# A change to a kernel

A Trainium2 kernel in raw Bass. Each change is traced through the code before it is run; then its result is given, and at the end why.

## The inputs

From the reference program:

~~~python
D_MODEL = 1024
BATCH = 1
SEQ = 2048
DEPTH = 1
CTX_LEN = 256
GRID_W = 64
EXPAND = 2
MIX_WIDTH = EXPAND * D_MODEL
HGRN_WIDTH = MIX_WIDTH // 2
FOURIER_WIDTH = MIX_WIDTH - HGRN_WIDTH
HGRN_HEAD_DIM = 128
HGRN_HEADS = HGRN_WIDTH // HGRN_HEAD_DIM
FOURIER_GROUPS = 4
FOURIER_GROUP_DIM = FOURIER_WIDTH // FOURIER_GROUPS
IN_WIDTH = 5 * HGRN_WIDTH + 2 * FOURIER_WIDTH
CHUNK = 32
POS_BASE = 10000.0
EPS = 1e-6
F_MIN = 1e-6
kernel_name = "hybrid_hgrn2_fnet_prefix"
F32 = jnp.float32
_drawn_inputs = setup_inputs
def setup_inputs(seed: int = 0) -> dict:
    key = jax.random.key(seed)
    ks = jax.random.split(key, 14)
    d = D_MODEL
    nrm = lambda k, s: jax.random.normal(k, s, dtype=F32)
    return {
        "x": nrm(ks[0], (BATCH, SEQ, d)),
        "c": nrm(ks[1], (BATCH, d)),
        "ctx": nrm(ks[2], (BATCH, CTX_LEN, d)),
        "c_ctx": nrm(ks[3], (d,)),
        "norm_w": 1.0 + 0.02 * nrm(ks[4], (DEPTH, d)),
        "w_ada": 0.5 * d ** -0.5 * nrm(ks[5], (DEPTH, d, 3 * d)),
        "b_ada": 0.01 * nrm(ks[6], (DEPTH, 3 * d)),
        "w_in": d ** -0.5 * nrm(ks[7], (DEPTH, d, IN_WIDTH)),
        "lower_bounds": 1.0 + 0.1 * nrm(ks[8], (2, DEPTH, HGRN_WIDTH)),
        "hgrn_norm_w": 1.0 + 0.02 * nrm(ks[9], (DEPTH, HGRN_WIDTH)),
        "w_fourier": FOURIER_GROUP_DIM ** -0.5 * nrm(ks[10], (DEPTH, FOURIER_GROUPS, FOURIER_GROUP_DIM, FOURIER_GROUP_DIM)),
        "b_fourier": 0.01 * nrm(ks[11], (DEPTH, FOURIER_WIDTH)),
        "w_out": MIX_WIDTH ** -0.5 * nrm(ks[12], (DEPTH, MIX_WIDTH, d)),
        "final_norm_w": 1.0 + 0.02 * nrm(ks[13], (d,)),
    }
def setup_inputs(seed=0):
    import zlib
    import numpy as np
    out = dict(_drawn_inputs(seed))
    spreads = {}
    factors = {'ctx': 51.148,
     'c_ctx': 64.0,
     'norm_w': 8.0,
     'b_ada': 8.0,
     'hgrn_norm_w': 27.864,
     'b_fourier': 51.017,
     'final_norm_w': 7.815}
    for name, (base, spread) in spreads.items():
        noise = np.random.default_rng([zlib.crc32(name.encode()), seed]).standard_normal(out[name].shape)
        drawn = base * np.exp(spread * noise) if base else spread * noise
        out[name] = __import__('jax').numpy.asarray(drawn.astype(out[name].dtype))
    for name, factor in factors.items():
        out[name] = (out[name] * factor).astype(out[name].dtype)
    return out
~~~

## The kernel

This version passes the check below. Parts that the changes do not touch are left out, as marked.

~~~python
from contextlib import ExitStack
from dataclasses import dataclass
import concourse.bass as bass
import numpy as np
from concourse import mybir
from concourse.alu_op_type import AluOpType as ALU
F32 = mybir.dt.float32
F32R = mybir.dt.float32r
U8 = mybir.dt.uint8
ACT = mybir.ActivationFunctionType
AX = mybir.AxisListType
P = 128
D = 1024
SEQ = 2048
CTX = 256
GRID_W = 64
KT = D // P
HEADS = 8
HG = HEADS * P
FG = 4
FC = 256
FW = FG * FC
MIX = HG + FW
NT = SEQ // P
GRP = 512
NG = SEQ // GRP
TPG = GRP // P
EPS = 1e-6
F_MIN = 1e-6
COL_I, COL_ZF, COL_ZB, COL_Q, COL_GA, COL_U, COL_GF = (HG * 0, HG, 2 * HG, 3 * HG, 4 * HG, 5 * HG, 5 * HG + FW)
DMA = 16
def mm3(nc, out, st_hi, st_lo, mv_hi, mv_lo, start, stop):
    nc.tensor.matmul(out, st_hi, mv_hi, start=start, stop=False)
    nc.tensor.matmul(out, st_hi, mv_lo, start=False, stop=False)
    return nc.tensor.matmul(out, st_lo, mv_hi, start=False, stop=stop)
def wait_count(engine, sem, n):
    if n > 0:
        engine.wait_ge(sem, n)
def row_on_all(ap_1d, n):
    return ap_1d.rearrange("(o n) -> o n", o=1).to_broadcast([P, n])
class Room:
    def __init__(self, nc, stage):
        self.nc, self.stage, self.stack, self.sems = nc, stage, ExitStack(), []
    def __enter__(self):
        return self
    def __exit__(self, failed, *a):
        self.stack.close()
    def clear(self, pool, but=()):
        kept = [s.num for s in but]
        for s in self.sems:
            if s.num not in kept:
                pool.sem_clear(s)
    def sb(self, name, shape, dt=F32):
        return self.stack.enter_context(self.nc.sbuf_tensor(f"{self.stage}_{name}", shape, dt))
    def at(self, name, shape, offset, dt=F32):
        return self.nc.alloc_sbuf_tensor_at(f"{self.stage}_{name}", shape, dt, offset=offset)
    def slab(self, name, size):
        self.sb(name, [P, size], U8)
        return self.nc.sbuf_base - size
    def ps(self, name, shape=(P, GRP), dt=F32):
        return self.stack.enter_context(self.nc.psum_tensor(f"{self.stage}_{name}", list(shape), dt))
    def sem(self, name):
        s = self.stack.enter_context(self.nc.semaphore(f"{self.stage}_{name}"))
        self.sems.append(s)
        return s
PIECES = {
    "query": (COL_Q, ACT.Silu, 1.0),
    "key_f": (COL_ZF, ACT.Sigmoid, -1.0),
    "key_b": (COL_ZB, ACT.Sigmoid, -1.0),
    "gate_f": (COL_GF, ACT.Silu, 1.0),
    "wave": (COL_U, ACT.Copy, 1.0),
}
OF_NEXT = ("query", "key_f", "key_b")
OF_THIS = ("gate_f", "wave")
W = 256
H_GROUP = KT * GRP * 4
N_BLOCKS = HG // W
KB = 1024
WORK = 78 * KB
HALF_LINE = 64
@dataclass
class Handover:
    z_done: object
    sig_done: object
    key_t_copied: object
    s_done: object
    s_copied: object
    s_out: object
    gate_row_done: object
    gate_added: object
    gate_out: object
    product: object
    evacuated: object
    stored: list
    masks_in: object
# ... lines 96 to 100 left out
def front(nc, block, r, work, bank, x_rows, ctx_rows, w_ada, w_in, conds, b_ada, b_ada_cols, norm_w_cols, bounds_cols, row_codes, col_code, masks_in,
          ident, masks, one_minus_lb, h_base, h_hi, h_lo, states, value_rows, gate_rows_a, pieces, gate_row):
# ... lines 103 to 105 left out
    HC = KT * CTX * 4
# ... lines 107 to 126 left out
    hc_base = work + 60 * KB
    hc_hi, hc_lo = r.at("hc_hi", [P, KT, CTX], hc_base, F32R), r.at("hc_lo", [P, KT, CTX], hc_base + HC, F32R)
    raw = r.at("raw", [P, KT, W], work)
    hi = [r.at("hi0", [P, KT, W], work + 8192, F32R), r.at("hi1", [P, KT, W], work + 28672, F32R)]
    lo = [r.at("lo0", [P, KT, W], work + 16384, F32R), r.at("lo1", [P, KT, W], work + 36864, F32R)]
    out = [r.at(f"out{i}", [P, 2, W], work + 24576 + 2048 * i) for i in range(2)]
    rows_sc = [r.at(f"rows_sc{i}", [2, GRP], work + at) for i, at in enumerate((24576, 26624, 57344, 59392))]
    stage0 = [r.at(f"stage{b}", [P, D], work + 28672 + 4096 * b) for b in range(4)]
    TMP = 3
    tmp = [r.at(f"tmp{i}", [P, GRP], work + 45056 + 2048 * i) for i in range(TMP)]
    col = r.at("col", [P, H], work + 51200)
    junk = r.at("junk", [P, D], work + 53248)
    v_ctx = r.at("v_ctx", [P, CT, HG], work + 45056)
    key = r.at("key", [P, 2, CTX], work + 53248)
    gate = r.at("gate", [P, 2, CTX], work + 55296)
    key_t = r.at("key_t", [P, 2, CT, P], work + 57344)
    state = r.at("state", [P, 2, P], work + 59392)
    little = work + 76 * KB
# ... lines 145 to 160 left out
    ps_row = [bank[i][0:2, :] for i in range(4)]
    ps_vec = bank[0][:, 0:4 * KT].rearrange("p (m s) -> p m s", s=2)
    ps_gate, ps_z = bank[5], bank[4][:].rearrange("p (d t) -> p d t", d=2)
    ps_kt = bank[6][:].rearrange("p (d t k) -> p d t k", d=2, t=CT)
    ps_s = bank[7][:, 0:2 * P].rearrange("p (d e) -> p d e", d=2)
# ... lines 166 to 180 left out
    w_view = w_in[0].rearrange("(k p) n -> p k n", p=P)
# ... lines 182 to 186 left out
    @block.gpsimd
    def _(pool):
        pool.memset(ident[:], 0.0).then_inc(cleared, 1)
        pool.wait_ge(cleared, 1)
        pool.affine_select(out=ident[:], in_=ident[:], compare_op=ALU.not_equal, fill=1.0, base=0,
                           pattern=[[-1, P]], channel_multiplier=1).then_inc(ident_done, 1)
    @block.sync
# ... lines 194 to 259 left out
    @block.vector
    def _(v):
# ... lines 262 to 270 left out
        def split_rows(g):
            for k in range(KT):
                e = g * KT + k
                v.wait_ge(modulated, e + 1)
                nc.vector.tensor_copy(h_hi[g][:, k, :], tmp[e % TMP][:]).then_inc(split_hi, 1)
                v.wait_ge(split_hi, e + 1)
                nc.vector.tensor_tensor(h_lo[g][:, k, :], tmp[e % TMP][:], h_hi[g][:, k, :].bitcast(F32),
# ... lines 278 to 294 left out
        def weigh(h):
# ... lines 296 to 298 left out
            for d in range(2):
                last = nc.vector.tensor_scalar(key[:, d, :], key[:, d, :], one_minus_lb[:, d, h:h + 1], None, ALU.mult)
            last.then_inc(key_done, 1)
            v.wait_ge(key_done, m + 1)
            nc.vector.tensor_scalar(gate[:], key[:], -1.0, 1.0, ALU.mult, ALU.add).then_inc(gate_raw, 1)
# ... lines 304 to 310 left out
            nc.vector.tensor_tensor(key[:, 0, 0:CTX - 1], key[:, 0, 0:CTX - 1], gate[:, 0, 1:CTX], ALU.mult)
            nc.vector.tensor_tensor(key[:, 1, 1:CTX], key[:, 1, 1:CTX], gate[:, 1, 0:CTX - 1], ALU.mult).then_inc(weighed, 1)
# ... lines 313 to 327 left out
        nc.vector.tensor_scalar(one_minus_lb[:], lb_inv[:], -1.0, 1.0, ALU.mult, ALU.add).then_inc(lb_done, 1)
# ... lines 329 to 397 left out
    @block.scalar
    def _(act):
# ... lines 400 to 411 left out
        def modulate_rows(g):
            for k in range(KT):
# ... lines 414 to 416 left out
                nc.scalar.activation(tmp[e % TMP][:], bank[4 + e % 4][:], ACT.Identity, scale=mod_mul[:, k, 0:1],
                                     bias=mod_add[:, k, 0:1]).then_inc(modulated, 1)
        def modulate_context():
            for k in range(KT):
# ... lines 421 to 424 left out
                nc.scalar.activation(tmp[e % TMP][:, 0:CTX], bank[4 + f % 4][:, at:at + CTX], ACT.Identity,
                                     scale=mod_mul[:, k, 1:2], bias=mod_add[:, k, 1:2]).then_inc(modulated, 1)
        def evacuate_rows(kind, n, f):
# ... lines 428 to 431 left out
            nc.scalar.activation(out[o][:], bank[n_fill % 4][:].rearrange("p (u w) -> p u w", u=2), FUNC[kind]).then_inc(evacuated, 1)
            act.wait_ge(evacuated, n_fill + 1)
            act.dma_start(token_rows[kind][:, 2 * f:2 * f + 2, n * W:(n + 1) * W], out[o][:]).then_inc(stored[o], DMA)
        def evacuate_context_value(n):
            n_fill = fill_of(0, n, KT)
            act.wait_ge(product, n_fill + 1)
            nc.scalar.activation(v_ctx[:, :, n * W:(n + 1) * W], bank[n_fill % 4][:].rearrange("p (u w) -> p u w", u=2),
                                 ACT.Copy).then_inc(evacuated, 1)
        def evacuate_first(name, unit):
# ... lines 441 to 445 left out
            nc.scalar.activation(flat, bank[n_fill % 4][:], PIECES[name][1], scale=PIECES[name][2]).then_inc(evacuated, 1)
            act.wait_ge(evacuated, n_fill + 1)
            act.dma_start(pieces[name][0:P, group * GRP:(group + 1) * GRP], flat).then_inc(stored[o], DMA)
        def leave_z(h):
# ... lines 450 to 452 left out
            nc.scalar.activation(key[:], ps_z, ACT.Sigmoid, scale=-1.0).then_inc(sig_done, 1)
# ... lines 454 to 471 left out
        act.dma_start(masks[:], masks_in).then_inc(masks_in_sem, DMA)
# ... lines 473 to 534 left out
        for unit in range(2 * NG, 3 * NG):
            evacuate_first("query", unit)
        for f in range(KT):
            evacuate_rows(1, NB - 1, f)
    @block.tensor
    def _(pe):
        def turn_rows(g):
            for k in range(KT):
                e = g * KT + k
                wait_count(pe, modulated, e - 3)
                for u in range(TPG):
# ... lines 546 to 548 left out
                    last = nc.tensor.transpose(bank[4 + e % 4][:, u * P:(u + 1) * P], xs[t][:, k * P:(k + 1) * P], ident[:])
                last.then_inc(turned, 1)
        def turn_context():
            pe.wait_ge(normed, TILES)
            for f in range(KT // 2):
                pe.wait_ge(modulated, T_FILLS + f - 3)
                for half in range(2):
                    k = 2 * f + half
                    for u in range(CT):
                        at = half * CTX + u * P
                        last = nc.tensor.transpose(bank[4 + f % 4][:, at:at + P], xs[NT + u][:, k * P:(k + 1) * P], ident[:])
                last.then_inc(turned, 1)
        def rows_fill(kind, n, f):
# ... lines 562 to 568 left out
            for u in range(2):
                t = 2 * f + u
                at = slice(t % TPG * P, (t % TPG + 1) * P) if f < KT else slice(u * P, (u + 1) * P)
                a_hi, a_lo = (h_hi[t // TPG], h_lo[t // TPG]) if f < KT else (hc_hi, hc_lo)
                for k in range(KT):
                    if kind == 0 and n == 0 and f < KT and u == 0:
                        pe.wait_ge(split_done, f // 2 * KT + k + 1)
                    last = mm3(nc, bank[n_fill % 4][:, u * W:(u + 1) * W], a_hi[:, k, at], a_lo[:, k, at],
# ... lines 577 to 588 left out
        def turn_key(h):
# ... lines 590 to 592 left out
            for d in range(2):
                for t in range(CT):
                    last = nc.tensor.transpose(ps_kt[:, d, t, :], key[:, d, t * P:(t + 1) * P], ident[:])
# ... lines 596 to 612 left out
        def first_unit(p, at, unit):
# ... lines 614 to 617 left out
            for k in range(KT):
                last = mm3(nc, bank[n_fill % 4][:], hi[b][:, k, at:at + P], lo[b][:, k, at:at + P], h_hi[group][:, k, :],
                           h_lo[group][:, k, :], k == 0, k == KT - 1)
# ... lines 621 to 627 left out
        def turn_shift_and_scale(i):
            pe.wait_ge(rows_copied, i + 1)
            for m in range(4 * i, 4 * i + 4):
                last = nc.tensor.transpose(ps_vec[:, m, :], rows_sc[i][:, (m - 4 * i) * P:(m - 4 * i + 1) * P], ident[0:2, 0:2])
# ... lines 632 to 695 left out
MASKED = 3
def score_masks():
    s, t = np.arange(P)[:, None], np.arange(P)[None, :]
    masks = np.zeros((P, 2, MASKED, P), np.uint8)
    for d in range(2):
        a, b = (s, t) if d == 0 else (P - 1 - s, P - 1 - t)
        masks[:, d, 0] = (a // BASE == b // BASE) & (a <= b)
        masks[:, d, 1] = (b // BASE % 2 == 1) & (a // BASE == b // BASE - 1)
        masks[:, d, MASKED - 1] = a // 16 < b // 16
    return masks
# ... lines 706 to 719 left out
def heads(nc, block, r, front_room, work, bank, handed, w_in, one_minus_lb, ident, masks, h_hi, h_lo, states, value_rows, scratch, o_rows):
# ... lines 721 to 723 left out
    PARTS = [slice(at, at + 32) for at in range(0, P, 32)]
# ... lines 725 to 732 left out
    HC, VALUES, QUERY_W, RAW, GATE_W, OUT_ROWS, LITTLE = (work + i * KB for i in (60, 44, 28, 0, 8, 24, 76))
# ... lines 734 to 742 left out
    query = [[piece(f"query{d}{b}", at + d * row) for b, at in enumerate((VALUES + 6 * row, RAW))] for d in range(2)]
    key = [[piece(f"key{d}{b}", at + d * row) for b, at in enumerate((HC + 6 * row, RAW + 2 * row))] for d in range(2)]
    value = [[tiles(f"value{d}{b}", at + d * row) for b, at in enumerate((VALUES, GATE_W + 4 * row))] for d in range(2)]
# ... lines 746 to 751 left out
    score = [tiles(f"score{d}", at) for d, at in enumerate((GATE_W + 7 * row, LITTLE))]
    o = [tiles(f"o{d}", OUT_ROWS + d * row) for d in range(2)]
    ps_proj = bank[4:6]
    by_tile = [b[:].rearrange("p (t n) -> p t n", n=P) for b in bank]
# ... lines 756 to 772 left out
    w_view = w_in[0].rearrange("(k p) n -> p k n", p=P)
# ... lines 774 to 792 left out
        at = 2 * GRP // BASE - 2 * GRP // b
        return total[d][:, at:at + GRP // b]
    def halves_at(h, g, slot):
        return sum(map(len, SLOTS_OF[h][:g])) + SLOTS_OF[h][g].index(slot) if slot in SLOTS_OF[h][g] else None
    def next_step(h, g):
        return (h, g + 1) if g < NG - 1 else (h + 1, 0)
    @block.gpsimd
    def _(pool):
        def turn(h, first=0):
            for j, (name, head) in list(enumerate(PIECES_OF[h]))[first:]:
                wait_count(pool, lo_done, FIRST_PIECE[h] + j)
                pool.dma_start(raw[:], w_view[:, :, bass.ds(PIECES[name][0] + head * P, P)]).then_inc(w_here, DMA)
        pool.wait_ge(handed.z_done, HEADS)
        name, head = PIECES_OF[0][0]
        pool.dma_start(raw[:], w_view[:, :, bass.ds(PIECES[name][0] + head * P, P)]).then_inc(w_here, DMA)
        pool.wait_ge(handed.product, handed.first_fills)
        for d in range(2):
            pool.memset(first_half[d][:], 0.0).then_inc(near_cleared, 1)
        pool.wait_ge(handed.product, handed.all_fills)
        pool.wait_ge(handed.gate_out, N_BLOCKS * DMA)
        for d in range(2):
            pool.memset(score[d][:], 0.0).then_inc(score_cleared, 1)
        turn(0, first=1)
        for h in range(1, HEADS - 1):
            turn(h)
            if h == 2:
                for d in range(2):
                    pool.wait_ge(product[d], PROD * NG * h)
                    pool.wait_ge(o_stored[d], NG * h * DMA)
                front_room.clear(pool)
        turn(HEADS - 1)
    @block.sync
    def _(sp):
        def start_state(h):
            for d in range(2):
                wait_count(sp, chained[d], CHAIN * NG * h)
                sp.dma_start(state[d][:, TPG, :], states[d][bass.ds(h * P, P), :]).then_inc(start_here[d], DMA)
        def load(h, g, parts=("key", "value", "query")):
            for d in range(2):
                t = group_of(d, g) * GRP
                sem, b = loaded[d][g % 2], g % 2
                if "key" in parts:
                    sp.dma_start(key[d][b][:], scratch[key_names[d]][bass.ds(h * P, P), t:t + GRP]).then_inc(sem, DMA)
                if "value" in parts:
                    sp.dma_start(value[d][b][:], value_rows[t:t + GRP, bass.ds(h * P, P)].rearrange("(t p) n -> p t n", p=P)
                                 ).then_inc(sem, DMA)
                if "query" in parts:
                    sp.dma_start(query[d][b][:], scratch["query"][bass.ds(h * P, P), t:t + GRP]).then_inc(sem, DMA)
        def first_loads():
            for o_stage in range(2):
                sp.wait_ge(handed.stored[o_stage], handed.keys_stored)
            sp.wait_ge(handed.z_done, HEADS)
            sp.wait_ge(handed.s_done, HEADS)
            load(0, 0, ("key", "value"))
            for o_stage in range(2):
                sp.wait_ge(handed.stored[o_stage], handed.queries_stored)
            sp.wait_ge(handed.s_out, HEADS * 2 * DMA)
            load(0, 0, ("query",))
            sp.wait_ge(handed.product, handed.first_fills)
            start_state(0)
            sp.wait_ge(handed.gate_row_done, N_BLOCKS)
            load(0, 1, ("key", "query"))
            sp.wait_ge(handed.product, handed.all_fills)
            load(0, 1, ("value",))
            for o_stage in range(2):
                sp.wait_ge(handed.stored[o_stage], handed.all_stored)
            sp.wait_ge(handed.gate_out, N_BLOCKS * DMA)
        def turn(h, last):
            if h:
                start_state(h)
            for g in range(0 if h else 1, NG):
                if g == NG - 1 and last:
                    break
                for d in range(2):
                    wait_count(sp, product[d], PROD * (NG * h + g))
                if g < NG - 1:
                    load(h, g + 1)
                else:
                    for b in range(2):
                        wait_count(sp, proj_stored[b], (FIRST_UNIT[h] // 2 + 6) * DMA)
                    load(h + 1, 0)
        first_loads()
        for h in range(HEADS - 1):
            turn(h, False)
        turn(HEADS - 1, True)
    @block.tensor
    def _(pe):
        def project_half(h, g, slot):
            n = halves_at(h, g, slot)
            if n is None:
                return
            unit, half = n // 2, n % 2
            j, group = unit // NG, unit % NG
            b = PIECE_SLOT[j]
            if group == 0 and half == 0:
                wait_count(pe, lo_done, FIRST_PIECE[h] + j + 1)
            if half == 0:
                if unit < 2:
                    wait_count(pe, proj_copied, FIRST_UNIT[h])
                else:
                    wait_count(pe, proj_copied, FIRST_UNIT[h] + unit - 1)
            for k in range(half * KT // 2, (half + 1) * KT // 2):
                done = mm3(nc, ps_proj[unit % 2][:], hi[b][:, k, :], lo[b][:, k, :],
                           h_hi[group][:, k, :], h_lo[group][:, k, :],
                           k == 0, k == KT - 1)
            if half == 1:
                done.then_inc(proj_done, 1)
        def tile(ap, t):
            return ap[:, t * P:(t + 1) * P]
        def step(h, g, last):
            n, b = NG * h + g, g % 2
            project_half(h, g, 0)
            for d in range(2):
                wait_count(pe, loaded[d][b], (2 * h + g // 2 + 1) * LOADS * DMA)
                wait_count(pe, operand[d], OPS * n + 1)
                for t in range(TPG):
                    for part in PARTS:
                        for half, keys in enumerate((first_half[d], key[d][b])):
                            done = nc.tensor.matmul(half_block(ps[d][0][part, t, part], d, half), tile(keys, t)[:, part],
                                                    half_block(tile(query[d][b], t)[:, part], d, half), start=True, stop=True)
                done.then_inc(product[d], 1)
            project_half(h, g, 1)
            project_half(h, g, 2)
            if n == 0:
                pe.wait_ge(handed.evacuated, handed.all_fills)
            for i in range(2):
                for d in range(2):
# ... lines 920 to 924 left out
                    for t in range(TPG):
                        for part in PARTS:
                            done = nc.tensor.matmul(meeting(ps[d][BANK_OF[i]][part, t, part], d, LEVELS[i]), tile(key[d][b], t)[:, part],
                                                    meeting(tile(query[d][b], t)[:, part], d, LEVELS[i]), start=True, stop=True)
                    done.then_inc(product[d], 1)
                project_half(h, g, 3 + i)
            for i, size in ((2, 32), (3, 64)):
                for d in range(2):
                    wait_count(pe, operand[d], OPS * n + 2 + i)
                for t in range(TPG):
                    for pair in range(P // (2 * size)):
                        for d in range(2):
                            s, q = (2 * pair, 2 * pair + 1) if d == 0 else (2 * pair + 1, 2 * pair)
                            s, q = slice(s * size, (s + 1) * size), slice(q * size, (q + 1) * size)
                            done = nc.tensor.matmul(ps[d][2][s, t, q], tile(key[d][b], t)[:, s], tile(query[d][b], t)[:, q],
# ... lines 940 to 944 left out
            for d in range(2):
                wait_count(pe, operand[d], OPS * n + OPS)
                wait_count(pe, copied[d], MASKED * n + 1)
                for t in range(TPG):
                    done = nc.tensor.transpose(ps[d][0][:, t, :], tile(key[d][b], t), ident[:])
                done.then_inc(product[d], 1)
            project_half(h, g, 8)
            for d in range(2):
                wait_count(pe, key_t_copied[d], n + 1)
                wait_count(pe, copied[d], MASKED * n + 2)
                for t in range(TPG):
                    done = nc.tensor.matmul(ps[d][1][:, t, :], key_t[d][:, t, :], value[d][b][:, t, :], start=True, stop=True)
                done.then_inc(product[d], 1)
            project_half(h, g, 9)
            for d in range(2):
                wait_count(pe, copied[d], MASKED * n + MASKED)
                wait_count(pe, chained[d], CHAIN * n + TPG)
                for t in range(TPG):
                    before = t if d == 0 else TPG - 1 - t
                    nc.tensor.matmul(ps[d][2][:, t, :], score[d][:, t, :], value[d][b][:, t, :], start=True, stop=False)
                    done = nc.tensor.matmul(ps[d][2][:, t, :], tile(query[d][b], t), state[d][:, before, :], start=False, stop=True)
                done.then_inc(product[d], 1)
        pe.wait_ge(handed.sig_done, HEADS)
        pe.wait_ge(handed.gate_added, N_BLOCKS)
        pe.wait_ge(handed.key_t_copied, HEADS)
        pe.wait_ge(handed.s_copied, HEADS)
# ... lines 971 to 975 left out
    @block.scalar
    def _(act):
# ... lines 978 to 1002 left out
        def step(h, g, last):
# ... lines 1004 to 1012 left out
            for d in range(2):
                wait_count(act, product[d], PROD * n + OUT)
                wait_count(act, o_stored[d], n * DMA)
                if n == 0:
                    for sem in handed.stored:
                        act.wait_ge(sem, handed.all_stored)
# ... lines 1019 to 1030 left out
    @block.vector
    def _(v):
# ... lines 1033 to 1042 left out
        def copy_scores(d, c, bank):
            dst, mask, src = score[d][:], masks[:, d, c:c + 1, :], ps[d][bank][:]
# ... lines 1045 to 1047 left out
        def prepare(h, g, part):
            n, b = NG * h + g, g % 2
            for d in range(2):
                if part == 0:
                    wait_count(v, loaded[d][b], (2 * h + g // 2 + 1) * LOADS * DMA)
                    nc.vector.tensor_scalar(key[d][b][:], key[d][b][:], one_minus_lb[:, d, bass.ds(h, 1)], None,
                                            ALU.mult).then_inc(gated[d], 1)
                elif part == 1:
                    wait_count(v, gated[d], GATED * n + 1)
                    nc.vector.tensor_scalar(gate[d][:], key[d][b][:], -1.0, 1.0, ALU.mult, ALU.add).then_inc(gated[d], 1)
# ... lines 1058 to 1071 left out
        def first_operands(h, g):
            n, b = NG * h + g, g % 2
            for d in range(2):
                qs, ks, f, inv = (in_blocks(ap[:], d) for ap in (query[d][b], key[d][b], gate[d], inverse[d]))
# ... lines 1076 to 1083 left out
        def step(h, g, last):
            n, b = NG * h + g, g % 2
            ends = last and g == NG - 1
            for d in range(2):
                qs, ks, f = (in_blocks(ap[:], d) for ap in (query[d][b], key[d][b], gate[d]))
# ... lines 1089 to 1093 left out
                wait_count(v, copied[d], MASKED * n)
                nc.vector.tensor_tensor(total_of(d, BASE), f[:, :, 0], f[:, :, BASE - 1], ALU.mult).then_inc(totalled[d], 1)
            if n == 0:
                v.wait_ge(score_cleared, 2)
                v.wait_ge(handed.masks_in, DMA)
            for d in range(2):
                copy_scores(d, 0, 0)
            for i, size in enumerate(LEVELS):
                for d in range(2):
                    qs, ks = ordered(query[d][b][:], d, size), ordered(key[d][b][:], d, size)
# ... lines 1104 to 1111 left out
                    wait_count(v, copied[d], MASKED * n + min(i + 1, MASKED - 1))
# ... lines 1113 to 1124 left out
            for d in range(2):
                copy_scores(d, MASKED - 1, 2)
            for d in range(2):
                wait_count(v, chained[d], CHAIN * n)
                if g == 0:
                    wait_count(v, start_here[d], (h + 1) * DMA)
                wait_count(v, product[d], PROD * n + 1)
                nc.vector.tensor_copy(state[d][:, 0, :], state[d][:, TPG, :]).then_inc(chained[d], 1)
            for j in range(TPG):
                for d in range(2):
                    t = j if d == 0 else TPG - 1 - j
                    wait_count(v, chained[d], CHAIN * n + j + 1)
                    if j == 0:
                        wait_count(v, product[d], PROD * n + INC)
                        wait_count(v, totalled[d], TOT * n + TOT)
                    nc.vector.scalar_tensor_tensor(state[d][:, j + 1, :], state[d][:, j, :], total_of(d, P)[:, j:j + 1],
                                                   ps[d][1][:, t, :], ALU.mult, ALU.add).then_inc(chained[d], 1)
            if g == NG - 1 and not last:
                split_low(h + 1, 0)
            if not ends:
                first_operands(*next_step(h, g))
        def turn(h, last):
            for g in range(NG):
                step(h, g, last)
        v.wait_ge(w_here, DMA)
        nc.vector.tensor_copy(hi[0][:], raw[:]).then_inc(hi_done, 1)
        split_low(0, 0)
        v.wait_ge(handed.s_done, HEADS)
        for part in range(GATED + 1):
            prepare(0, 0, part)
        v.wait_ge(near_cleared, 2)
        first_operands(0, 0)
        for h in range(HEADS - 1):
            turn(h, False)
        turn(HEADS - 1, True)
    return Leaving(product=product, proj_done=proj_done, proj_copied=proj_copied, proj_stored=proj_stored, key_t_copied=key_t_copied,
                   o_copied=o_copied, o_stored=o_stored, w_here=w_here, all_products=PROD * NG * HEADS,
                   all_units=FIRST_UNIT[HEADS], units_of_head=FIRST_UNIT[1], steps=NG * HEADS)
HALF, QUART = SEQ // 2, SEQ // 4
TAIL_ROOM = 207 * KB + 256
QT = QUART // P
def wave_tables():
    t, m = np.arange(QUART, dtype=np.int64)[:, None], np.arange(QUART, dtype=np.int64)[None, :]
    turn = lambda k: 2 * np.pi * (t * k % SEQ) / SEQ
    tab = np.stack([np.cos(turn(2 * m)), np.cos(turn(2 * m + 1)), np.sin(turn(2 * m)), np.sin(turn(2 * m + 1))])
    tab[3, 0] = (-1.0) ** m[0]
    c = np.arange(FC, dtype=np.int64)
    ang = 2 * np.pi * (c[:, None] * c[None, :] % FC) / FC
    chan = np.stack([np.cos(ang), np.sin(ang)]) / np.sqrt(SEQ * FC)
    sign = (-1.0) ** np.arange(QUART)
    return (tab.reshape(4, QT, P, QUART).transpose(2, 0, 1, 3).astype(np.float32),
            chan.reshape(2, 2, P, FC).transpose(2, 0, 1, 3).astype(np.float32),
            np.broadcast_to(sign.reshape(QT, P).T[:, :, None], (P, QT, 2)).astype(np.float32),
            sign[None, :].astype(np.float32))
def tail(nc, block, r, heads_room, base, bank, left, ident, tables_in, chan_in, sign_cols_in, sign_row_in, w_fourier, b_cols_in, wave, gate_f, y_f,
         x_rows, row_codes, col_code, w_out, o_rows, gate_rows_a, gate_row, hgrn_cols_in, final_norm_w, out_rows):
    CC = FC // P
    H = D // 2
    F_FIRST = 6
    FOLD, SMALL_W, TAB = 0, 64 * KB + HALF_LINE, 80 * KB + 2 * HALF_LINE
    PARTS, ROWS, LITTLE = 144 * KB + 2 * HALF_LINE, 176 * KB + 3 * HALF_LINE, 204 * KB + 3 * HALF_LINE
    TAB_PLACE = (0, 2, 1, 3)
    def at(name, shape, offset, dt=F32):
        return r.at(name, shape, base + offset, dt)
    tab_hi = [at(f"tab_hi{a}", [P, QT, QUART], TAB + 16 * KB * TAB_PLACE[a], F32R) for a in range(4)]
    tab_raw, tab_lo = ([at(f"{n}{a}", [P, QT, QUART], TAB + 16 * KB * TAB_PLACE[a] + 8 * KB, dt) for a in range(4)]
                       for n, dt in (("tab_raw", F32), ("tab_lo", F32R)))
    u = at("u", [P, CC, SEQ], FOLD)
    once = [at(f"once{i}", [P, CC, HALF + 1], FOLD + 16 * KB + i * (8 * KB + 32)) for i in range(2)]
    fold_hi, fold_lo = (at(n, [P, CC, SEQ], FOLD + HALF_LINE + (32 + 16 * i) * KB, F32R) for i, n in enumerate(("fold_hi", "fold_lo")))
    chan = at("chan", [P, 2, CC, FC], SMALL_W)
    w = at("w", [P, CC, FC], SMALL_W + 4 * KB)
    cw = at("cw", [P, CC, FC], SMALL_W + 6 * KB)
    cw_hi, cw_lo = (at(n, [P, 2, CC, FC], SMALL_W + HALF_LINE + (8 + 4 * i) * KB, F32R) for i, n in enumerate(("cw_hi", "cw_lo")))
    p_hi = [at(f"p_hi{a}", [P, QT, FC], PARTS + 4 * KB * a, F32R) for a in range(4)]
    p_lo = [at(f"p_lo{a}", [P, QT, FC], PARTS + 16 * KB + 4 * KB * a, F32R) for a in range(4)]
    sine = at("sine", [P, 2, QUART], ROWS)
    y = at("y", [P, SEQ], ROWS + 4 * KB)
    g = [at(f"g{c}", [P, SEQ], ROWS + (12 + 8 * c) * KB) for c in range(CC)]
    raw_sign_row, sign_row = at("raw_sign_row", [1, 2], LITTLE + 2 * KB + 288), at("sign_row", [1, 2], LITTLE + 2 * KB + 320, F32R)
    mid_hi, mid_lo = (at(n, [1, FC], LITTLE + i * KB, F32R) for i, n in enumerate(("mid_hi", "mid_lo")))
    sign_cols = at("sign_cols", [P, QT, 2], LITTLE + 2 * KB, F32R)
    raw_sign = at("raw_sign", [P, QT, 2], LITTLE + 2 * KB + 32)
    b_cols = at("b_cols", [P, FW // P], LITTLE + 2 * KB + 64)
    def w_slot(k):
        return FOLD + HALF_LINE + (k - KT) * 8 * KB if k >= KT else TAB + (2 * TAB_PLACE[k // 2] + k % 2) * 8 * KB
    w_hi = [at(f"w_hi{k}", [P, D], w_slot(k), F32R) for k in range(2 * KT)]
    w_raw, w_lo = ([at(f"{n}{k}", [P, D], w_slot(k) + 4 * KB, dt) for k in range(2 * KT)] for n, dt in (("w_raw", F32), ("w_lo", F32R)))
    F_SETS = (SMALL_W, SMALL_W + 8 * KB, ROWS)
    f_hi = [at(f"f_hi{i}", [P, KT, P], F_SETS[i], F32R) for i in range(3)]
    f_raw, f_lo = ([at(f"{n}{i}", [P, KT, P], F_SETS[i] + 4 * KB, dt) for i in range(3)] for n, dt in (("f_raw", F32), ("f_lo", F32R)))
    o = [[at(f"o{d}{b}", [P, D], PARTS + (8 * b + 4 * d) * KB) for b in range(2)] for d in range(2)]
    ga = [at(f"ga{b}", [P, D], PARTS + (16 + 4 * b) * KB) for b in range(2)]
    a_hi, a_lo = (at(n, [P, KT, P], PARTS + (24 + 4 * i) * KB, F32R) for i, n in enumerate(("a_hi", "a_lo")))
    x = [at(f"x{b}", [P, D], ROWS + 4 * KB * b) for b in range(2)]
    res_gate, fnw, work, tmp = (at(n, [P, D], ROWS + (8 + 4 * i) * KB) for i, n in enumerate(("res_gate", "fnw", "work", "tmp")))
    row, col = (at(n, [P, H], ROWS + (24 + 2 * i) * KB) for i, n in enumerate(("row", "col")))
    hn = at("hn", [P, HEADS], LITTLE + 2 * KB + 96)
    eps = at("eps", [P, 1], LITTLE + 2 * KB + 128)
    stat = at("stat", [P, 3, HEADS], LITTLE + 2 * KB + 160)
    fin = at("fin", [P, 3], LITTLE + 2 * KB + 256)
    ps_y = bank[0:4]
    ps_p, ps_w = ([bank[i + j][:].rearrange("p (t n) -> p t n", t=2) for j in range(2)] for i in (4, 6))
    ps_top = bank[4]
    ps_o = [bank[6:8], bank[4:6], bank[0:2]]
    ps_t = [bank[2 + i][:].rearrange("p (k n) -> p k n", n=P) for i in range(2)]
    def sems(*names):
        return (r.sem(n) for n in names)
    u_here, chan_here, small_here = sems("u_here", "chan_here", "small_here")
    w_four_here = r.sem("w_four_here")
    table_here = [r.sem(f"table_here{a}") for a in range(4)]
    g_here, stored = ([r.sem(f"{n}{c}") for c in range(CC)] for n in ("g_here", "stored"))
    once_done, fold_done, fold_hi_done, fold_lo_done, set_once = sems("once_done", "fold_done", "fold_hi_done", "fold_lo_done", "set_once")
    table_hi_done, table_lo_done, signs_ready = sems("table_hi_done", "table_lo_done", "signs_ready")
    cw_done, cw_copied, cw_hi_done, cw_lo_done, mid_done, mid_hi_done, mid_lo_done = sems(
        "cw_done", "cw_copied", "cw_hi_done", "cw_lo_done", "mid_done", "mid_hi_done", "mid_lo_done")
    p_done, p_hi_done, p_lo_done = sems("p_done", "p_hi_done", "p_lo_done")
    y_done, sine_copied, combined, top_done, top_copied, y_gated = sems("y_done", "sine_copied", "combined", "top_done", "top_copied", "y_gated")
    w_here = [r.sem(f"w_here{k}") for k in range(2 * KT)]
    w_hi_done, w_lo_done = sems("w_hi_done", "w_lo_done")
    f_here = [r.sem(f"f_here{i}") for i in range(3)]
    f_hi_done, f_lo_done, f_used = sems("f_hi_done", "f_lo_done", "f_used")
    o_here, x_here, out_stored = ([r.sem(f"{n}{b}") for b in range(2)] for n in ("o_here", "x_here", "out_stored"))
    rows_here, hn_here, eps_set = sems("rows_here", "hn_here", "eps_set")
    summed, squared, reduced, rooted, inverted, scaled, gated, turned, a_hi_done, a_lo_done, a_used = sems(
        "summed", "squared", "reduced", "rooted", "inverted", "scaled", "gated", "turned", "a_hi_done", "a_lo_done", "a_used")
    coded, products_used, residual, row_squared, row_rooted, row_inverted, finished = sems(
        "coded", "products_used", "residual", "row_squared", "row_rooted", "row_inverted", "finished")
    LATE = (left.w_here, *w_here, *f_here, f_hi_done, f_lo_done, f_used, *o_here, *x_here, *out_stored, summed, squared, reduced, rooted, inverted, scaled,
            gated, turned, a_hi_done, a_lo_done, a_used, coded, products_used, residual, row_squared, row_rooted, row_inverted,
            finished)
    small = ((raw_sign, sign_cols_in), (raw_sign_row, sign_row_in[:, 0:2]), (b_cols, b_cols_in))
    w_view = w_out[0].rearrange("(k p) n -> k p n", p=P)
    W_ORDER = [*range(KT, 2 * KT), 0, 1, 4, 5, 2, 3, 6, 7]
    A_ORDER = (0, 2, 1, 3)
    M_LAST = 2 * FG - 1
    by_head = lambda ap: ap.rearrange("p (h n) -> p h n", h=HEADS)
    def array(ap, a):
        return ap[:, :, a * QUART:(a + 1) * QUART]
    def y_turn(m, a):
        return 4 * m + A_ORDER.index(a) + 1
    F_SPLITS = [*((t, 0, F_FIRST) for t in range(3)), *((t, F_FIRST, KT) for t in range(3)), *((t, 0, KT) for t in range(3, NT))]
    def f_set(t):
        return t if t < 3 else (t - 3) % 2
    def f_split(t, first_k):
        return F_SPLITS.index((t, first_k, F_FIRST if first_k == 0 and t < 3 else KT)) + 1
# ... lines 1271 to 1273 left out
    @block.gpsimd
    def _(pool):
        for d in range(2):
            pool.wait_ge(left.product[d], left.all_products)
# ... lines 1278 to 1294 left out
        r.clear(pool, but=LATE)
        heads_room.clear(pool, but=LATE)
    @block.sync
    def _(sp):
        def pieces_stored(n):
            heads_done = 2 * n + 2
            for sem in left.proj_stored:
                sp.wait_ge(sem, min(left.units_of_head * heads_done, left.all_units) // 2 * DMA)
# ... lines 1303 to 1331 left out
        sp.wait_ge(left.proj_done, left.all_units)
# ... lines 1333 to 1338 left out
        for d in range(2):
            sp.wait_ge(left.product[d], left.all_products)
# ... lines 1341 to 1363 left out
        for d in range(2):
            sp.wait_ge(left.o_stored[d], left.steps * DMA)
# ... lines 1366 to 1393 left out
    @block.vector
    def _(v):
# ... lines 1396 to 1462 left out
        def reduce_squares(t):
            v.wait_ge(squared, t + 1)
            wait_count(v, inverted, t)
            nc.vector.tensor_reduce(stat[:, 0, :], by_head(work[:]), AX.X, ALU.add).then_inc(reduced, 1)
# ... lines 1467 to 1503 left out
        v.wait_ge(left.proj_done, left.all_units)
# ... lines 1505 to 1591 left out
    @block.scalar
    def _(act):
# ... lines 1594 to 1633 left out
        def square(t):
            act.wait_ge(summed, t + 1)
            wait_count(act, reduced, t)
            nc.scalar.activation(work[:], o[0][t % 2][:], ACT.Square).then_inc(squared, 1)
# ... lines 1638 to 1654 left out
        act.wait_ge(left.proj_done, left.all_units)
# ... lines 1656 to 1664 left out
        for d in range(2):
            act.wait_ge(left.o_stored[d], left.steps * DMA)
# ... lines 1667 to 1734 left out
    @block.tensor
    def _(pe):
# ... lines 1737 to 1823 left out
        def turn_heads(t):
            pe.wait_ge(gated, t + 1)
            if t:
                pe.wait_ge(a_lo_done, t)
            for k in range(KT):
                last = nc.tensor.transpose(ps_t[k // 4][:, k % 4, :], o[0][t % 2][:, k * P:(k + 1) * P], ident[:])
            last.then_inc(turned, 1)
        for d in range(2):
            pe.wait_ge(left.key_t_copied[d], left.steps)
        pe.wait_ge(chan_here, DMA)
        channel_weights(0)
        for n in range(FG):
            middle(n)
            if n == 0:
                pe.wait_ge(left.proj_copied, left.all_units)
            channels(n)
            if n == 0:
                for d in range(2):
                    pe.wait_ge(left.o_copied[d], left.steps)
                pe.wait_ge(small_here, len(small) * DMA)
                pe.wait_ge(signs_ready, 2)
            waves(n, 0)
            if n < FG - 1:
                channel_weights(n + 1)
            waves(n, 1)
        f_part(0, 0, F_FIRST)
        pe.wait_ge(top_copied, 2 * FG)
        f_part(1, 0, F_FIRST)
        pe.wait_ge(combined, 4 * FG)
        f_part(2, 0, F_FIRST)
        turn_heads(0)
        f_part(0, F_FIRST, KT)
        f_part(1, F_FIRST, KT)
        for t in range(NT):
            a_part(t, 0)
            if t + 1 < NT:
                turn_heads(t + 1)
            a_part(t, 1)
            if t == 0:
                f_part(2, F_FIRST, KT)
            elif t + 2 < NT:
                f_part(t + 2, 0, KT)
    return LATE
def program(nc, x, ctx, w_ada, b_ada, w_in, w_fourier, w_out, final_norm_w, conds, b_ada_cols, norm_w_cols, bounds_cols,
            hgrn_cols, b_fourier_cols, row_codes, col_code, masks_in, tables, chan_tables, sign_cols, sign_row, out):
    def scratch(name, shape):
        return nc.dram_tensor(name, shape, F32).ap()
    gate_row = scratch("residual_gate", (1, D))
    states = [scratch(f"context_state{d}", (HG, P)) for d in range(2)]
    value_rows, gate_rows_a = scratch("value_rows", (SEQ, HG)), scratch("gate_rows_a", (SEQ, HG))
    o_rows = [scratch(f"head_out{d}", (SEQ, HG)) for d in range(2)]
    pieces = {name: scratch(f"piece_{name}", (HG, SEQ)) for name in PIECES}
    y_f = scratch("fourier_out", (FW, SEQ))
    with Room(nc, "all") as r, Room(nc, "head") as heads_room:
        ident = r.sb("ident", [P, P])
        r.sb("lead", [P, HALF_LINE], U8)
        base = r.slab("room", TAIL_ROOM)
        bank = [r.ps(f"bank{i}") for i in range(8)]
        work = base + 128 * KB + 3 * HALF_LINE
        with Room(nc, "hidden") as s:
            masks = s.at("masks", [P, 2, MASKED, P], work + WORK, U8)
            one_minus_lb = s.at("one_minus_lb", [P, 2, HEADS], work + WORK + 2 * MASKED * P)
            h_hi = [s.at(f"h_hi{g}", [P, KT, GRP], base + g * H_GROUP, F32R) for g in range(NG)]
            h_lo = [s.at(f"h_lo{g}", [P, KT, GRP], base + (NG + g) * H_GROUP, F32R) for g in range(NG)]
        with nc.Block() as block:
            with Room(nc, "front") as front_room:
                handed = front(nc, block, front_room, work, bank, x[0], ctx[0], w_ada, w_in, conds, b_ada, b_ada_cols, norm_w_cols,
                               bounds_cols, row_codes, col_code, masks_in, ident, masks, one_minus_lb, base, h_hi, h_lo, states,
                               value_rows, gate_rows_a, pieces, gate_row)
                left = heads(nc, block, heads_room, front_room, work, bank, handed, w_in, one_minus_lb, ident, masks, h_hi, h_lo,
                             states, value_rows, pieces, o_rows)
            with Room(nc, "tail") as tail_room:
                late = tail(nc, block, tail_room, heads_room, base, bank, left, ident, tables, chan_tables, sign_cols, sign_row,
                            w_fourier[0].rearrange("g c d -> (g c) d"), b_fourier_cols, pieces["wave"], pieces["gate_f"], y_f, x[0],
                            row_codes, col_code, w_out, o_rows, gate_rows_a, gate_row, hgrn_cols, final_norm_w, out[0])
        with nc.Block() as block:
            @block.gpsimd
            def _(pool):
                for sem in late:
                    pool.sem_clear(sem)
def as_columns(v):
    return np.ascontiguousarray(np.asarray(v).reshape(-1, P).T)
def position_codes():
    quarter = D // 4
    omega = np.power(np.float32(10000.0), -np.arange(quarter, dtype=np.float32) / np.float32(quarter))
    def code(n):
        angle = (np.arange(n, dtype=np.float32)[:, None] * omega[None, :]).astype(np.float64)
        return np.concatenate([np.sin(angle), np.cos(angle)], axis=-1).astype(np.float32)
    return code(SEQ // GRID_W), code(GRID_W)
AS_GIVEN = ["x", "ctx", "w_ada", "b_ada", "w_in", "w_fourier", "w_out", "final_norm_w"]
def kernel(**inputs):
    import concourse.bacc as bacc
    from concourse.bass_utils import run_bass_kernel_spmd
    nc = bacc.Bacc("TRN2", target_bir_lowering=False, num_devices=1)
    row_code, col_code = position_codes()
    tables, chan_tables, sign_cols, sign_row = wave_tables()
    given = {name: inputs[name] for name in AS_GIVEN}
    given |= {
        "conds": np.stack([as_columns(inputs["c"]), as_columns(inputs["c_ctx"])], axis=-1),
        "b_ada_cols": as_columns(inputs["b_ada"]),
        "norm_w_cols": as_columns(inputs["norm_w"]),
        "bounds_cols": as_columns(inputs["lower_bounds"]).reshape(P, 2, HEADS),
        "hgrn_cols": as_columns(inputs["hgrn_norm_w"]),
        "b_fourier_cols": as_columns(inputs["b_fourier"]),
        "row_codes": np.repeat(row_code, GRID_W, axis=0), "col_code": col_code, "masks": score_masks(),
        "tables": tables, "chan_tables": chan_tables, "sign_cols": sign_cols, "sign_row": sign_row,
    }
    arrays, args = {}, []
    for name, a in given.items():
        a = np.ascontiguousarray(a)
        arrays[f"in_{name}"] = a
        args.append(nc.dram_tensor(f"in_{name}", a.shape, mybir.dt.from_np(a.dtype), kind="ExternalInput").ap())
    args.append(nc.dram_tensor("out", (1, SEQ, D), F32, kind="ExternalOutput").ap())
    program(nc, *args)
    return run_bass_kernel_spmd(nc, [arrays], core_ids=[0]).results[0]["out"]
~~~

## The check

Each version is built for the chip and then run in the instruction-level simulator with its race detector on. The run must end, and the outputs must be finite and agree with the reference within bounds. A version can fail by a data race, a semaphore race, a deadlock, NaN or inf, wrong values, a read of memory that it has not written, or a refusal by the build. The simulator fills memory that was never written with NaN and refuses most reads of bytes that still belong to an earlier tile.

## Change 1, to the kernel above

~~~diff
--- before.py
+++ after.py
@@ -851,9 +851,9 @@
             sp.wait_ge(handed.product, handed.first_fills)
             start_state(0)
             sp.wait_ge(handed.gate_row_done, N_BLOCKS)
-            load(0, 1, ("key", "query"))
+            load(0, 1, ("query",))
             sp.wait_ge(handed.product, handed.all_fills)
-            load(0, 1, ("value",))
+            load(0, 1, ("key", "value"))
             for o_stage in range(2):
                 sp.wait_ge(handed.stored[o_stage], handed.all_stored)
             sp.wait_ge(handed.gate_out, N_BLOCKS * DMA)
@@ -1880,9 +1880,10 @@
         base = r.slab("room", TAIL_ROOM)
         bank = [r.ps(f"bank{i}") for i in range(8)]
         work = base + 128 * KB + 3 * HALF_LINE
+        heads_work = work + HALF_LINE
         with Room(nc, "hidden") as s:
-            masks = s.at("masks", [P, 2, MASKED, P], work + WORK, U8)
-            one_minus_lb = s.at("one_minus_lb", [P, 2, HEADS], work + WORK + 2 * MASKED * P)
+            masks = s.at("masks", [P, 2, MASKED, P], heads_work + WORK, U8)
+            one_minus_lb = s.at("one_minus_lb", [P, 2, HEADS], heads_work + WORK + 2 * MASKED * P)
             h_hi = [s.at(f"h_hi{g}", [P, KT, GRP], base + g * H_GROUP, F32R) for g in range(NG)]
             h_lo = [s.at(f"h_lo{g}", [P, KT, GRP], base + (NG + g) * H_GROUP, F32R) for g in range(NG)]
         with nc.Block() as block:
@@ -1890,7 +1891,7 @@
                 handed = front(nc, block, front_room, work, bank, x[0], ctx[0], w_ada, w_in, conds, b_ada, b_ada_cols, norm_w_cols,
                                bounds_cols, row_codes, col_code, masks_in, ident, masks, one_minus_lb, base, h_hi, h_lo, states,
                                value_rows, gate_rows_a, pieces, gate_row)
-                left = heads(nc, block, heads_room, front_room, work, bank, handed, w_in, one_minus_lb, ident, masks, h_hi, h_lo,
+                left = heads(nc, block, heads_room, front_room, heads_work, bank, handed, w_in, one_minus_lb, ident, masks, h_hi, h_lo,
                              states, value_rows, pieces, o_rows)
             with Room(nc, "tail") as tail_room:
                 late = tail(nc, block, tail_room, heads_room, base, bank, left, ident, tables, chan_tables, sign_cols, sign_row,
~~~

### Trace

1. Hunks, in order.
   - `first_loads`: the early `load(0, 1, …)` drops "key", and the late one gains it. This touches `key[d][1]`, `loaded[d][1]` and the sync queue.
   - `program`, first part: `heads_work = work + HALF_LINE` (+64 bytes). `masks` and `one_minus_lb` move up 64 bytes.
   - `program`, second part: `heads` receives `heads_work`, so every buffer it places moves up 64 bytes. `front` keeps `work`, and `tail` keeps `base`.

2. Space. `work` is base + 128 KB + 192. `masks` starts at base + 206 KB + 256 and takes 768 bytes, then `one_minus_lb` takes 64, ending at base + 207 KB + 64. `TAIL_ROOM` is 207 KB + 256, so 192 bytes remain. The heads' `score[1]` at LITTLE ends at heads_work + 78 KB, exactly where `masks` starts. Nothing overflows.

3. Semaphore counts for hunk one. `loaded[d][1]` still receives three increments of 16 per direction (query, then key and value). Consumers wait for the full `(2 * h + g // 2 + 1) * LOADS * DMA`, so splitting the group differently leaves the total intact. Could the later key load deadlock? The added wait in front of it is `handed.product` reaching `all_fills`. The sync queue already had to pass that wait before the value load, which the same consumers need. No new cycle appears.

4. Why the key moved. With row = 2 KB (`RAW + 2 * row` plus two rows reaches GATE_W at 8 KB, and `VALUES + 6 * row` plus two rows reaches HC at 60 KB), `key[1][1]` occupied 6 to 8 KB. It now ends at work + 8 KB + 64, inside the front's `hi0` at `work + 8192`. `hi0` is a matmul operand until the last fill. The wait on `all_fills` orders the load behind those reads, so this spill is closed.

5. Other spills across front boundaries, offsets from `work`:
   - `query[1][1]` ends at 4 KB + 64, still in front `raw`. Its load keeps `gate_row_done`.
   - `value[1][1]` ends at 20 KB + 64, still in `lo0`, after `all_fills`.
   - `query[1][0]` ends at 60 KB + 64, in `hc_hi`. Its load follows `z_done` and `s_done`; the context matmul waits that would tie these together are partly left out.
   - `value[1][0]` ends at 48 KB + 64, in `v_ctx` or `tmp2`, after `s_done`.
   - `key[1][0]` ends at 76 KB + 64, in the front's `little` area. What lies there is left out, so nothing is concluded.

6. `score[0]` sits at `GATE_W + 7 * row` = 22 KB and is 2 KB long, as `[P, TPG, P]` fp32 matching `ps`. Before, it ended at 24 KB. Now it covers work + 22 KB + 64 to work + 24 KB + 64. The front's `out0` starts at `work + 24576` = 24 KB, so the last 64 bytes of `score[0]` are the first 16 floats of `out0` on every partition. Is the first write to `score[0]` ordered after the last use of `out0`?

7. The write is on Pool:
   `pool.wait_ge(handed.product, handed.all_fills)`
   `pool.wait_ge(handed.gate_out, N_BLOCKS * DMA)`
   `pool.memset(score[d][:], 0.0)`.
   `out0` is used by ScalarE: `nc.scalar.activation(out[o][:], bank[n_fill % 4]…)`, then `act.wait_ge(evacuated, n_fill + 1)`, then the store `act.dma_start(…, out[o][:]).then_inc(stored[o], DMA)`. The front's scalar block ends with `evacuate_rows(1, NB - 1, f)` for f = 0 to 7, over two stages; consecutive units share `out`, so one of the last ones uses `out0`.

8. Does `product` cover that? `product` is incremented by the matmul; the evacuation consumes the product afterwards, and the store comes later still. At `all_fills` the final evacuations and stores can all be outstanding, since four banks rotate. `gate_out` counts the gate-row stores; no gate work follows the evacuations in the scalar tail, so it gives no order for them. The waits that would give it, on `handed.stored` at `all_stored`, stand on sync at the end of `first_loads` and on ScalarE before it writes `o` at n == 0. Pool has neither.

9. Could another engine give Pool that order indirectly? Pool's preceding waits are `z_done`, `product` at `first_fills`, and the two above. None is set by the stores. The Trainium skill's architecture page says engines run in parallel and synchronize only through semaphores, and the DMA page says data is known to have landed only at the full completion count. So the memset of `score[0]` and the last `out0` evacuation, and the DMA read of `out0`, have no order. The suspicion stands.

10. Tail side, briefly: `value[1][0]` now reaches base + 176 KB + 256, into the tail's ROWS start (176 KB + 192), where `sine` lies. Most of the tail's ordering lines are left out, so no claim is made.

11. Weighing. The counts, space and moved key load hold. The Pool memset of `score[0]` overlaps `out0` by 64 bytes with no wait on `handed.stored`, a missing edge on any schedule. Corrupted gate rows could also result, but an unordered pair should be reported first. The forecast is a data race between Pool's memset and the front's last evacuation or store from `out0`.

Verdict before the run: it fails with a data race (chance of passing: 7 in 100).

### Result

The version failed with a data race.

~~~text
RaceCondition: Single-core race (core 0)
WRITE(head_score0_6010) without proper synchronization with prior op READ(front_out0_67) that updates front_stored0 to 608, but this WRITE only waited on front_stored0 >= 560. The prior op is SDMA packets on HWDGE queue of Activation (qActDynamicHW) engines 0,1,2,3,4,5,6,7,8,9,10,11,12,13,14,15 (#96 on engine 0).
Prior Instruction I-1463 : ACT DMACopy wait:S[front_evacuated]>=79 out=[dt.float32@gate_rows_a_set+1573632:[[1024, 128], [131072, 2], [1, 256]]] in=[dt.float32@front_out0_67_set:[[512, 128], [256, 2], [1, 256]]] queue=qActDynamicHW mode=Copy oob_is_err=True cce_op=AluOpType.bypass single_packet=False ant_dge_precooked=True  update:S[front_stored0]+=16
Current Instruction I-6023 :  PL Memset wait:S[front_gate_out]>=64 out=[dt.float32@head_score0_6010_set:[[512, 128], [1, 512]]] mode=Const constant=0  update:S[head_score_cleared]++1
~~~

## Trying a fix

Steps 6 to 9 found this. The WRITE is Pool's `score[0]` memset; the READ is ScalarE's store #96 from `out0`, reaching `front_stored0` 608, while Pool's order covers only 560. Pool must wait for `handed.stored` at `all_stored`, which keeps the shift.

~~~diff
--- before.py
+++ after.py
@@ -811,4 +811,6 @@
         pool.wait_ge(handed.product, handed.all_fills)
         pool.wait_ge(handed.gate_out, N_BLOCKS * DMA)
+        for o_stage in range(2):
+            pool.wait_ge(handed.stored[o_stage], handed.all_stored)
         for d in range(2):
             pool.memset(score[d][:], 0.0).then_inc(score_cleared, 1)
~~~

Both output stages are then fully stored before either memset, so the read of `out0` and the evacuation before it are ordered. The front's stores need nothing that Pool issues later, so a deadlock is unlikely. Among the remaining risks is the tail: `query[1][0]` now reaches 64 bytes into `g[0]`, and `score[1]` into `sign_cols` and `raw_sign`, for example, whose first writes are left out. Likely those follow `all_products`, which makes a pass more probable than not. Chance of passing: 72 in 100.

The patched version passed the check.

The run confirms the missing Pool wait on the simulator; the patched version was not run on a chip. The patch cures the fault and keeps the shift. `stored[1]` orders more than this overlap needs, since `out1` starts at 26 KB; the memsets can no longer overlap the last front stores. "store #96" is wrong: 96 counts packets on engine 0, the store is I-1463. The tail doubts rested on left-out lines.

## Why change 1 failed

Before the change `score[0]` ended at 24 KB, where `out0` starts, so Pool's waits were sufficient because the two only touched. A chip would be exposed too: a late store could send zeros to `gate_rows_a`; harm depends on timing. The rule comes from code and message: a write to bytes that another engine's instructions or DMAs used in an earlier stage must be ordered after those reads and writes there have completed, by a wait of its own or through other waits.

The trace in hindsight. The forecast was right, with the reported cause. Steps 6 to 9 decided it.

Step 9, "None is set by the stores", fails as an answer to the indirect question: the message shows Pool ordered after `front_stored0` >= 560, 35 of 38 stores, likely through bank reuse and a ScalarE wait in left-out lines. Only 576, 592 and 608 remained open. The step's list of Pool's waits also omits `pool.wait_ge(cleared, 1)` in the front, which no store sets.

Step 5 lists "Other spills across front boundaries", but `query[1][1]` ending at 4 KB + 64 lies inside `raw` (0 to 8 KB), and `value[1][1]` at 20 KB + 64 inside `lo0` (16 to 24 KB); neither crosses one.

The stage chosen by `o` rested on left-out lines; the message confirms `out0`. The patched version keeps the overlaps at `hc_hi`, `little` and step 10's `sine`, and it passed, so the check found no fault there; which lines order them stays unseen.

To carry over. When a whole stage's base moves over memory shared with an earlier stage, recompute both ends of every moved buffer against the old buffers, and check that each new access is ordered, directly or through other waits, after the completion of the old accesses that conflict with it on the shared bytes. Here that was the last store from `out0`, not merely the matmul that fed it.
